# Start-up order: input loads moved between queues, staged admission of the first weight pieces, and the place of the sum-of-squares product in each first quad

A Trainium2 kernel in raw Bass, reviewed for correctness before it was run.

## The reference

~~~python
import jax, jax.numpy as jnp
from jax import lax
import numpy as np
D_MODEL = 1024
BATCH = 1
SEQ = 512
DEPTH = 2
D_MIX = D_MODEL
D_RNN = D_MIX // 2
D_RET = D_MIX - D_RNN
N_RNN_BLOCKS = 8
RNN_BLOCK = D_RNN // N_RNN_BLOCKS
CONV_WIDTH = 4
LRU_C = 8.0
N_RET_HEADS = 4
RET_HEAD_DIM = D_RET // N_RET_HEADS
CHUNK = 128
ROPE_BASE = 10000.0
D_FF = 2816
EPS = 1e-6
IN_SPLITS = [D_RNN, D_RNN, D_RET, D_RET, D_RET, D_RET]
D_IN = sum(IN_SPLITS)
kernel_name = 'hymba_rglru_retention_macaron'
def rmsnorm(x, g):
    xf = x.astype(jnp.float32)
    y = xf * lax.rsqrt(jnp.mean(xf * xf, axis=-1, keepdims=True) + EPS)
    return (y * g.astype(jnp.float32)).astype(x.dtype)
def head_rmsnorm(y):
    yf = y.astype(jnp.float32)
    return yf * lax.rsqrt(jnp.mean(yf * yf, axis=-1, keepdims=True) + EPS)
def swiglu(x, w_in, w_out):
    gate, up = jnp.split(x @ w_in, 2, axis=-1)
    return (jax.nn.silu(gate) * up) @ w_out
def causal_dwconv(x, w, b):
    seq = x.shape[1]
    k_taps = w.shape[0]
    xp = jnp.pad(x, ((0, 0), (k_taps - 1, 0), (0, 0)))
    y = xp[:, 0:seq] * w[0]
    for k in range(1, k_taps):
        y = y + xp[:, k:k + seq] * w[k]
    return y + b
def rg_lru(x, gate_a_w, gate_a_b, gate_x_w, gate_x_b, lam):
    bsz, seq, ch = x.shape
    xh = x.reshape(bsz, seq, N_RNN_BLOCKS, RNN_BLOCK)
    r_gate = jax.nn.sigmoid(jnp.einsum('bshi,hij->bshj', xh, gate_a_w).reshape(bsz, seq, ch) + gate_a_b).astype(jnp.float32)
    i_gate = jax.nn.sigmoid(jnp.einsum('bshi,hij->bshj', xh, gate_x_w).reshape(bsz, seq, ch) + gate_x_b).astype(jnp.float32)
    log_a = -LRU_C * r_gate * jax.nn.softplus(-lam.astype(jnp.float32))
    a = jnp.exp(log_a)
    u = jnp.sqrt(-jnp.expm1(2.0 * log_a)) * (i_gate * x.astype(jnp.float32))
    def combine(left, right):
        a1, b1 = left
        a2, b2 = right
        return a1 * a2, a2 * b1 + b2
    _, h = lax.associative_scan(combine, (a, u), axis=1)
    return h.astype(x.dtype)
def rotary(t, positions):
    half = t.shape[-1] // 2
    inv_freq = ROPE_BASE ** (-jnp.arange(half, dtype=jnp.float32) / half)
    ang = positions.astype(jnp.float32)[..., None] * inv_freq
    cos = jnp.cos(ang)[:, :, None, :]
    sin = jnp.sin(ang)[:, :, None, :]
    t1 = t[..., :half].astype(jnp.float32)
    t2 = t[..., half:].astype(jnp.float32)
    return jnp.concatenate([t1 * cos - t2 * sin, t1 * sin + t2 * cos], axis=-1).astype(t.dtype)
def chunkwise_retention(q, k, v, positions):
    bsz, seq, n_heads, dh = q.shape
    n_chunks = seq // CHUNK
    q = rotary(q, positions)
    k = rotary(k, positions) * (dh ** -0.5)
    log_gamma = jnp.log1p(-(2.0 ** (-5.0 - jnp.arange(n_heads, dtype=jnp.float32))))
    idx = jnp.arange(CHUNK, dtype=jnp.float32)
    rel = idx[:, None] - idx[None, :]
    decay = jnp.where(rel >= 0, jnp.exp(jnp.maximum(rel, 0.0)[None] * log_gamma[:, None, None]), 0.0)
    xi = jnp.exp((idx + 1.0)[None, :] * log_gamma[:, None])
    zeta = jnp.exp((CHUNK - 1.0 - idx)[None, :] * log_gamma[:, None])
    chunk_decay = jnp.exp(CHUNK * log_gamma)
    qc = q.reshape(bsz, n_chunks, CHUNK, n_heads, dh)
    kc = k.reshape(bsz, n_chunks, CHUNK, n_heads, dh)
    vc = v.reshape(bsz, n_chunks, CHUNK, n_heads, dh)
    scores = jnp.einsum('bnchd,bnmhd->bnhcm', qc, kc) * decay
    inner = jnp.einsum('bnhcm,bnmhe->bnche', scores, vc)
    kv = jnp.einsum('bnmhd,bnmhe,hm->nbhde', kc, vc, zeta)
    def step(state, kv_i):
        return chunk_decay[None, :, None, None] * state + kv_i, state
    _, prev = lax.scan(step, jnp.zeros(kv.shape[1:], kv.dtype), kv)
    cross = jnp.einsum('bnchd,nbhde->bnche', qc, prev) * xi.T[None, None, :, :, None]
    return (inner + cross).reshape(bsz, seq, n_heads, dh)
def setup_inputs(seed: int = 0) -> dict:
    key = jax.random.key(seed)
    ks = jax.random.split(key, 24)
    f32 = jnp.float32
    L = DEPTH
    def nrm(k, shape, scale):
        return jax.random.normal(k, shape, f32) * scale
    u = jax.random.uniform(ks[12], (L, D_RNN), f32, minval=0.9, maxval=0.999)
    a_base = u ** (1.0 / LRU_C)
    lru_lambda = jnp.log(a_base) - jnp.log1p(-a_base)
    offsets = jax.random.randint(ks[20], (BATCH, 1), 0, 4096, dtype=jnp.int32)
    positions = offsets + jnp.arange(SEQ, dtype=jnp.int32)[None, :]
    return {
        'x': nrm(ks[0], (BATCH, SEQ, D_MODEL), 1.0),
        'positions': positions,
        'norm_ffn1': 1.0 + nrm(ks[1], (L, D_MODEL), 0.02),
        'w_ffn1_in': nrm(ks[2], (L, D_MODEL, 2 * D_FF), D_MODEL ** -0.5),
        'w_ffn1_out': nrm(ks[3], (L, D_FF, D_MODEL), D_FF ** -0.5),
        'norm_mix': 1.0 + nrm(ks[4], (L, D_MODEL), 0.02),
        'w_in': nrm(ks[5], (L, D_MODEL, D_IN), D_MODEL ** -0.5),
        'conv_w': nrm(ks[6], (L, CONV_WIDTH, D_RNN), CONV_WIDTH ** -0.5),
        'conv_b': nrm(ks[7], (L, D_RNN), 0.01),
        'gate_a_w': nrm(ks[8], (L, N_RNN_BLOCKS, RNN_BLOCK, RNN_BLOCK), RNN_BLOCK ** -0.5),
        'gate_a_b': nrm(ks[9], (L, D_RNN), 0.01),
        'gate_x_w': nrm(ks[10], (L, N_RNN_BLOCKS, RNN_BLOCK, RNN_BLOCK), RNN_BLOCK ** -0.5),
        'gate_x_b': nrm(ks[11], (L, D_RNN), 0.01),
        'lru_lambda': lru_lambda,
        'w_out': nrm(ks[13], (L, D_MIX, D_MODEL), D_MIX ** -0.5),
        'norm_ffn2': 1.0 + nrm(ks[14], (L, D_MODEL), 0.02),
        'w_ffn2_in': nrm(ks[15], (L, D_MODEL, 2 * D_FF), D_MODEL ** -0.5),
        'w_ffn2_out': nrm(ks[16], (L, D_FF, D_MODEL), D_FF ** -0.5),
        'norm_final': 1.0 + nrm(ks[17], (D_MODEL,), 0.02),
    }
def reference(x, positions, norm_ffn1, w_ffn1_in, w_ffn1_out, norm_mix, w_in, conv_w, conv_b,
              gate_a_w, gate_a_b, gate_x_w, gate_x_b, lru_lambda, w_out, norm_ffn2,
              w_ffn2_in, w_ffn2_out, norm_final):
    bsz, seq, _ = x.shape
    split_idx = [int(s) for s in np.cumsum(IN_SPLITS)[:-1]]
    for l in range(DEPTH):
        x = x + 0.5 * swiglu(rmsnorm(x, norm_ffn1[l]), w_ffn1_in[l], w_ffn1_out[l])
        h = rmsnorm(x, norm_mix[l])
        proj = h @ w_in[l]
        rnn_x, rnn_gate, q, k, v, g = jnp.split(proj, split_idx, axis=-1)
        rnn_x = causal_dwconv(rnn_x, conv_w[l], conv_b[l])
        rnn_y = rg_lru(rnn_x, gate_a_w[l], gate_a_b[l], gate_x_w[l], gate_x_b[l], lru_lambda[l])
        rnn_y = rnn_y * jax.nn.gelu(rnn_gate)
        heads = (bsz, seq, N_RET_HEADS, RET_HEAD_DIM)
        ret = chunkwise_retention(q.reshape(heads), k.reshape(heads), v.reshape(heads), positions)
        ret_y = head_rmsnorm(ret).reshape(bsz, seq, D_RET).astype(x.dtype) * jax.nn.silu(g)
        x = x + jnp.concatenate([rnn_y, ret_y], axis=-1) @ w_out[l]
        x = x + 0.5 * swiglu(rmsnorm(x, norm_ffn2[l]), w_ffn2_in[l], w_ffn2_out[l])
    return rmsnorm(x, norm_final)
_drawn_inputs = setup_inputs
def setup_inputs(seed=0):
    import zlib
    import numpy as np
    out = dict(_drawn_inputs(seed))
    spreads = {}
    factors = {'norm_ffn1': 3.651,
     'gate_a_b': 64.0,
     'gate_x_b': 64.0,
     'norm_ffn2': 18.48,
     'norm_final': 23.674,
     'norm_mix': 7.62,
     'conv_b': 6.991}
    for name, (base, spread) in spreads.items():
        noise = np.random.default_rng([zlib.crc32(name.encode()), seed]).standard_normal(out[name].shape)
        drawn = base * np.exp(spread * noise) if base else spread * noise
        out[name] = __import__('jax').numpy.asarray(drawn.astype(out[name].dtype))
    for name, factor in factors.items():
        out[name] = (out[name] * factor).astype(out[name].dtype)
    return out
~~~

## The kernel before

This version passed the check below.

Parts that the change does not touch are left out, as marked.

~~~python
from contextlib import ExitStack
import concourse.bass as bass
from concourse import mybir
F32 = mybir.dt.float32
F32R = mybir.dt.float32r
I32 = mybir.dt.int32
ALU = mybir.AluOpType
ACT = mybir.ActivationFunctionType
P = 128
T = 512
D = 1024
DEPTH = 2
FF = 2816
HEADS = 4
DH = 128
LRU_C = 8.0
EPS = 1e-6
KC = D // P
FC = FF // P
TC = T // P
RC = 4
RING = 4
PIECE = KC
DOWN = (6, 6, 5, 5)
assert sum(DOWN) == FC
UP_Q, DOWN_Q, PROJ_Q, MERGE_Q = 2 * FC // RING, KC, 6, KC // RING
FFN_Q, MIX_Q = UP_Q + DOWN_Q, PROJ_Q + MERGE_Q
LAYER_Q = 2 * FFN_Q + MIX_Q
FFN_AT = (0, FFN_Q + MIX_Q)
MIX_AT = FFN_Q
FFN_O, MIX_O = RING * UP_Q + KC, RING * PROJ_Q + KC
LAYER_O = 2 * FFN_O + MIX_O
FFN_O_AT = (0, FFN_O + MIX_O)
MIX_O_AT = FFN_O
NORMS = 3 * DEPTH + 1
NORM_OF_FFN = (0, 2)
NORM_OF_MIX = 1
YS = HEADS + RC
G_AT = 0
CONV_W_AT = G_AT + NORMS * KC
CONV_B_AT = CONV_W_AT + DEPTH * 4 * RC
GATE_A_B_AT = CONV_B_AT + DEPTH * RC
GATE_X_B_AT = GATE_A_B_AT + DEPTH * RC
LAM_AT = GATE_X_B_AT + DEPTH * RC
FREQ_AT = LAM_AT + DEPTH * RC
NPAR = FREQ_AT + 1
TAPS = 4
TWO_PI_UNIT = 10 ** 36
TWO_PI_UNITS = 6283185307179586476925286766559005768
TWO_PI = TWO_PI_UNITS / TWO_PI_UNIT
PI_BELOW = 3.1415925
TURN = 2048.0
ROUND = 1.5 * 2.0 ** 23
# ... lines 54 to 60 left out
TURN_PARTS = two_pi_parts()
TRIG_STEPS = 20
def build(nc, xT, positions, params, w_up, w_down, w_proj, w_merge, gates, decay, eye, out):
    ctx = ExitStack()
    with ctx:
        def sb(name, shape, dt=F32):
            return ctx.enter_context(nc.sbuf_tensor(name, shape, dt))
        def sem(name):
            return ctx.enter_context(nc.semaphore(name))
# ... lines 70 to 81 left out
        sin = sb("sin", [P, T])
        angle = sb("angle", [P, T])
        par = sb("par", [P, NPAR])
        ones = sb("ones", [P, P])
        ident = sb("ident", [P, P])
        eps = sb("eps", [P, 1])
        one = sb("one", [P, 1])
        half_pi = sb("half_pi", [P, 1])
# ... lines 90 to 93 left out
        h_hi = hidden.enter_context(nc.sbuf_tensor("h_hi", [P, FC, T], F32R))
        h_lo = hidden.enter_context(nc.sbuf_tensor("h_lo", [P, FC, T], F32R))
# ... lines 96 to 123 left out
        banks = [ctx.enter_context(nc.psum_tensor(f"out{b}", [P, T], F32)) for b in range(RING)]
        ps_a = ctx.enter_context(nc.psum_tensor("ps_a", [P, T], F32))
        ps_b = ctx.enter_context(nc.psum_tensor("ps_b", [P, T], F32))
        ps_ret = ctx.enter_context(nc.psum_tensor("ps_ret", [P, T], F32))
        ps_sum = ctx.enter_context(nc.psum_tensor("ps_sum", [P, T], F32))
# ... lines 129 to 131 left out
        SCORES_BEFORE = {0: 1, 2: 2, 1: 4, 3: 4}
        x_loaded = [sem(f"x_loaded{m}") for m in range(KC)]
        par_loaded = sem("par_loaded")
        pos_loaded = sem("pos_loaded")
        eye_loaded = sem("eye_loaded")
        mix_loaded = sem("mix_loaded")
        w_loaded = [sem(f"w_loaded{s}") for s in range(RING)]
        out_stored = sem("out_stored")
        w_hi_done = sem("w_hi_done")
        w_split = sem("w_split")
        piece_used = sem("piece_used")
        out_read = sem("out_read")
# ... lines 144 to 148 left out
        trig_done = sem("trig_done")
        xg_hi_done = sem("xg_hi_done")
        xg_ready = sem("xg_ready")
        sq_done = sem("sq_done")
        sumsq_step = sem("sumsq_step")
        sum_done = sem("sum_done")
        root_done = sem("root_done")
        rms_done = sem("rms_done")
        silu_done = sem("silu_done")
        h_done = sem("h_done")
        h_hi_done = sem("h_hi_done")
        h_ready = sem("h_ready")
        tables_scaled = sem("tables_scaled")
        pad_done = sem("pad_done")
        gate_w_ready = sem("gate_w_ready")
        conv0_done = sem("conv0_done")
        conv_step = sem("conv_step")
        gates_done = sem("gates_done")
        sigmoid_done = sem("sigmoid_done")
        decay_step = sem("decay_step")
        ix_done = sem("ix_done")
        mult_sq_done = sem("mult_sq_done")
        mult_done = sem("mult_done")
        u_done = sem("u_done")
        scan_done = sem("scan_done")
        rot_step = sem("rot_step")
        qk_ready = sem("qk_ready")
        scores_done = sem("scores_done")
        probs_ready = sem("probs_ready")
        turned_done = sem("turned_done")
        v_tok_ready = sem("v_tok_ready")
        ret_done = sem("ret_done")
        ret_sq_done = sem("ret_sq_done")
        head_sum_done = sem("head_sum_done")
        head_root_done = sem("head_root_done")
        head_rms_done = sem("head_rms_done")
        ret_read = sem("ret_read")
        y_done = sem("y_done")
        y_hi_done = sem("y_hi_done")
        y_ready = sem("y_ready")
        g_silu_done = sem("g_silu_done")
        gelu_done = sem("gelu_done")
        final_done = sem("final_done")
        def piece(l, quad, s):
            return l * (LAYER_Q * RING) + quad * RING + s
        def used(n):
            return n + 1 + RING
        def read(o):
            return o + 1 + RING
        def after(count):
            return count + 1
        def norm_index(l, which):
            return l * 3 + which
        def g_col(j, m):
            return par[:, bass.ds(G_AT + j * KC + m, 1)]
        def chan(at, l, c):
            return par[:, bass.ds(at + l * RC + c, 1)]
        def f32(ap):
            return ap.bitcast(F32)
        block = ctx.enter_context(nc.Block())
        X_BY_SP, X_BY_ACT, X_BY_POOL = (1,), (0, 2, 3), (4, 5, 6, 7)
        def load_x(eng, m):
            eng.dma_start(x[:, m, :], xT[m]).then_inc(x_loaded[m], 16)
        @block.sync
        def _(sp):
            def load(l, quad, s, blocks, src):
                sp.wait_ge(w_split, piece(l, quad, s) + 1)
                sp.dma_start(raw[:, s, 0:blocks, :].rearrange("p j n -> p (j n)"), src)\
                  .then_inc(w_loaded[s], 16)
            def ffn(l, a):
                with sp.Fori(0, UP_Q) as i:
                    for s in range(RING):
                        load(l, FFN_AT[a] + i, s, PIECE, w_up[a][l, i, s])
                with sp.Fori(0, DOWN_Q) as m:
                    at = 0
                    for s in range(RING):
                        load(l, FFN_AT[a] + UP_Q + m, s, DOWN[s],
                             w_down[a][l, m, :, at * P:(at + DOWN[s]) * P])
                        at += DOWN[s]
            for m in X_BY_SP:
                load_x(sp, m)
            with sp.Fori(0, DEPTH) as l:
                ffn(l, 0)
                with sp.Fori(0, PROJ_Q) as i:
                    for s in range(RING):
                        load(l, MIX_AT + i, s, PIECE, w_proj[l, i, s])
                with sp.Fori(0, MERGE_Q) as i:
                    for s in range(RING):
                        load(l, MIX_AT + PROJ_Q + i, s, PIECE, w_merge[l, i, s])
                ffn(l, 1)
            for m in range(KC):
                sp.wait_ge(final_done, m + 1)
                sp.dma_start(out[m], x[:, m, :]).then_inc(out_stored, 16)
            sp.wait_ge(out_stored, 16 * KC)
        @block.gpsimd
        def _(pool):
            pool.memset(one[:], 1.0).then_inc(w_hi_done, 1)
            pool.memset(eps[:], EPS).then_inc(w_split, RING)
            for m in X_BY_POOL:
                load_x(pool, m)
            pool.dma_start(angle[:].bitcast(I32), positions).then_inc(pos_loaded, 16)
            pool.dma_start(ident[:], eye).then_inc(eye_loaded, 16)
            hi_value = pool.alloc_register("hi_value")
            def split(l, quad, s, blocks):
                n = piece(l, quad, s)
                src = raw[:, s, 0:blocks, :].rearrange("p j n -> p (j n)")
                hi = w_hi[:, s, 0:blocks, :].rearrange("p j n -> p (j n)")
                lo = w_lo[:, s, 0:blocks, :].rearrange("p j n -> p (j n)")
                pool.wait_ge(w_loaded[s], (l * LAYER_Q + quad + 1) * 16)
                pool.wait_ge(piece_used, n + 1)
                pool.reg_add(hi_value, pool.snap(n + 1), 1)
                pool.tensor_scalar(hi, src, 1.0, 0.0, ALU.mult, ALU.add).then_inc(w_hi_done, 1)
                pool.wait_ge(w_hi_done, hi_value)
                pool.tensor_tensor(lo, src, f32(hi), ALU.subtract).then_inc(w_split, 1)
            def phase(l, first_quad, quads, blocks):
                with pool.Fori(0, quads) as i:
                    for s in range(RING):
                        split(l, first_quad + i, s, blocks[s])
            with pool.Fori(0, DEPTH) as l:
                phase(l, FFN_AT[0], UP_Q, [PIECE] * RING)
                phase(l, FFN_AT[0] + UP_Q, DOWN_Q, DOWN)
                phase(l, MIX_AT, MIX_Q, [PIECE] * RING)
                phase(l, FFN_AT[1], UP_Q, [PIECE] * RING)
                phase(l, FFN_AT[1] + UP_Q, DOWN_Q, DOWN)
        @block.tensor
        def _(pe):
            pe.sem_inc(piece_used, RING)
            def product(l, quad, s, blocks, rhs_hi, rhs_lo, bank, start, stop, ready=None):
                n = piece(l, quad, s)
                pe.wait_ge(w_split, n + 1 + RING)
                for j, (slot_block, chunk) in enumerate(blocks):
                    if ready:
                        ready(j)
                    hi, lo = w_hi[:, s, slot_block, :], w_lo[:, s, slot_block, :]
                    first, last = start and j == 0, stop and j == len(blocks) - 1
                    pe.matmul(bank[:], hi, rhs_hi[:, chunk, :], start=first, stop=False)
                    pe.matmul(bank[:], hi, rhs_lo[:, chunk, :], start=False, stop=False)
                    mm = pe.matmul(bank[:], lo, rhs_hi[:, chunk, :], start=False, stop=last)
                mm.then_inc(piece_used, 1)
            all_chunks = [(j, j) for j in range(KC)]
            def x_product(l, quad, s, o, ready=None):
                pe.wait_ge(out_read, o + 1)
                product(l, quad, s, all_chunks, xg_hi, xg_lo, banks[s], True, True, ready)
            def sum_squares(j):
                pe.wait_ge(sumsq_step, (KC + 1) * (j + 1))
                pe.matmul(ps_sum[:], ones[:], sumsq[:], start=True, stop=True).then_inc(sum_done, 1)
            def first_quad(l, quad, o, j):
                def chunk_ready(kc):
                    pe.wait_ge(xg_ready, KC * j + kc + 1)
                x_product(l, quad, 0, o, chunk_ready)
                sum_squares(j)
                for s in range(1, RING):
                    x_product(l, quad, s, o + s)
            def ffn(l, a):
                quad, o, j = FFN_AT[a], l * LAYER_O + FFN_O_AT[a], norm_index(l, NORM_OF_FFN[a])
                first_quad(l, quad, o, j)
                with pe.Fori(1, UP_Q) as i:
                    for s in range(RING):
                        x_product(l, quad + i, s, o + i * RING + s)
                h_base = l * (2 * FC) + a * FC
                with pe.Fori(0, DOWN_Q // RING) as i:
                    for b in range(RING):
                        pe.wait_ge(out_read, o + RING * UP_Q + i * RING + b + 1)
                        at = 0
                        for s in range(RING):
                            def hidden_ready(j, at=at):
                                if at + j == 0:
                                    pe.wait_ge(h_ready, after(h_base + FC - 2))
                                elif at + j >= FC - 2:
                                    pe.wait_ge(h_ready, after(h_base + at + j + 1))
                            product(l, quad + UP_Q + i * RING + b, s,
                                    [(jj, at + jj) for jj in range(DOWN[s])], h_hi, h_lo,
                                    banks[b], s == 0, s == RING - 1, hidden_ready)
                            at += DOWN[s]
            def head_sum(l, h):
                pe.wait_ge(ret_sq_done, l * HEADS + h + 1)
                pe.matmul(ps_sum[:], ones[:], square[:], start=True, stop=True)\
                  .then_inc(head_sum_done, 1)
            def head_step(l, h, tail):
                quad, o = MIX_AT + 1 + h, l * LAYER_O + MIX_O_AT + (1 + h) * RING
                x_product(l, quad, 0, o)
                if tail:
                    head_sum(l, h - 1)
                x_product(l, quad, 1, o + 1)
                pe.wait_ge(gate_w_ready, l * RC + h + 1)
                pe.wait_ge(conv_step, l * (3 * RC) + h * 3 + 3)
                for n in range(2):
                    pe.matmul(ps_pair[n][:], gate_now[:, n, :], xc[:], start=True, stop=True)\
                      .then_inc(gates_done, 1)
                x_product(l, quad, 2, o + 2)
                pe.wait_ge(qk_ready, after((l * HEADS + h) * 2 + 2))
                pe.wait_ge(sigmoid_done, (l * RC + h) * 2 + 2)
                pe.wait_ge(ret_read, after(l * HEADS + h))
                for j, place in scores_in:
                    pe.matmul(place, k[:, j * P:(j + 1) * P],
                              q[:, j * P:T], start=True, stop=True).then_inc(scores_done, 1)
                pe.wait_ge(out_read, read(o + 2))
                pe.wait_ge(eye_loaded, 16)
                if tail:
                    pe.wait_ge(head_root_done, l * HEADS + h)
                for j in range(TC):
                    tr = pe.transpose(ps_sum[:, j * P:(j + 1) * P], vT[:, j * P:(j + 1) * P], ident[:])
                tr.then_inc(turned_done, 1)
                x_product(l, quad, 3, o + 3)
                pe.wait_ge(v_tok_ready, l * HEADS + h + 1)
                pe.wait_ge(probs_ready, (l * HEADS + h) * TC + TC)
                at = 0
                for j in range(TC):
                    mm = pe.matmul(ps_ret[:, j * P:T], v_tok[:, j, :], probs[:, at:at + T - j * P],
                                   start=j == 0, stop=j == TC - 1)
                    at += T - j * P
                mm.then_inc(ret_done, 1)
            def mix(l):
# ... lines 362 to 364 left out
                with pe.Fori(1, HEADS) as h:
                    head_step(l, h, True)
                x_product(l, quad + PROJ_Q - 1, 0, o + RING * (PROJ_Q - 1))
                head_sum(l, HEADS - 1)
                for s in range(1, RING):
                    x_product(l, quad + PROJ_Q - 1, s, o + RING * (PROJ_Q - 1) + s)
                order = [RC, RC + 1, RC + 2, 0, RC + 3, 1, 2, 3]
                with pe.Fori(0, MERGE_Q) as i:
# ... lines 373 to 386 left out
        def _(act):
            act.dma_start(par[:], params).then_inc(par_loaded, 16)
            for m in X_BY_ACT:
                load_x(act, m)
            def xg_high(j, m):
                act.activation(xg_hi[:, m, :], x[:, m, :], ACT.Identity, scale=g_col(j, m))\
# ... lines 393 to 399 left out
            def root(j):
                act.wait_ge(sum_done, j + 1)
                act.activation(square[:], ps_sum[:], ACT.Sqrt, scale=1.0 / D, bias=eps[:])\
                   .then_inc(root_done, 1)
            def up(l, a):
# ... lines 405 to 422 left out
            def head_root(l, h):
                act.wait_ge(head_sum_done, l * HEADS + h + 1)
                act.activation(head_rms[:], ps_sum[:], ACT.Sqrt, scale=1.0 / DH, bias=eps[:])\
                   .then_inc(head_root_done, 1)
            def y_high(l, nth, chunk, y=yv):
                act.wait_ge(y_done, l * YS + nth + 1)
                act.activation(y_hi[:, chunk, :], y[:], ACT.Copy).then_inc(y_hi_done, 1)
            def head_step(l, h, tail):
                if tail:
                    head_square(l, h - 1)
                act.wait_ge(out_read, read(l * LAYER_O + MIX_O_AT + h))
                act.activation(xc[:], xr[:, h, TAPS - 1:], ACT.Identity,
                               scale=par[:, bass.ds(CONV_W_AT + (l * TAPS + TAPS - 1) * RC + h, 1)],
                               bias=chan(CONV_B_AT, l, h)).then_inc(conv0_done, 1)
                if tail:
                    head_root(l, h - 1)
                    y_high(l, h - 1, RC + h - 1)
                act.wait_ge(scan_done, after(l * RC + h))
                act.wait_ge(gates_done, (l * RC + h) * 2 + 1)
                act.activation(r_gate[:], ps_a[:], ACT.Sigmoid, bias=chan(GATE_A_B_AT, l, h))\
                   .then_inc(sigmoid_done, 1)
                act.wait_ge(gates_done, (l * RC + h) * 2 + 2)
                act.activation(i_gate[:], ps_b[:], ACT.Sigmoid, bias=chan(GATE_X_B_AT, l, h))\
                   .then_inc(sigmoid_done, 1)
                act.wait_ge(sigmoid_done, (l * RC + h) * 2 + 1)
                act.activation(a_dec[:], r_gate[:], ACT.Exp, scale=lru_neg[:, bass.ds(l * RC + h, 1)])\
                   .then_inc(decay_step, 1)
                act.activation(a_mult[:], r_gate[:], ACT.Tanh, scale=lru_pos[:, bass.ds(l * RC + h, 1)])\
                   .then_inc(decay_step, 1)
                act.wait_ge(decay_step, (l * RC + h) * 3 + 2)
                act.activation(r_gate[:], a_dec[:], ACT.Square).then_inc(decay_step, 1)
                act.wait_ge(turned_done, l * HEADS + h + 1)
                act.activation(v_tok[:].rearrange("p j n -> p (j n)"), ps_sum[:], ACT.Copy)\
                   .then_inc(v_tok_ready, 1)
                act.wait_ge(mult_sq_done, l * RC + h + 1)
                act.activation(a_mult[:], a_mult[:], ACT.Sqrt).then_inc(mult_done, 1)
                act.wait_ge(out_read, read(l * LAYER_O + MIX_O_AT + (1 + h) * RING + 3))
                act.activation(g_silu[:], g_silu[:], ACT.Silu).then_inc(g_silu_done, 1)
            def gelu(l, c):
                act.wait_ge(out_read, read(l * LAYER_O + MIX_O_AT + RING * (PROJ_Q - 1) + c))
                act.activation(gelu_in[c][:], gelu_in[c][:], ACT.Gelu_apprx_tanh)\
                   .then_inc(gelu_done, 1)
            def mix(l):
                act.wait_ge(piece_used, used(piece(l, MIX_AT - 1, RING - 1)))
                act.dma_start(dec[:], decay).then_inc(mix_loaded, 16)
                act.dma_start(gate_w[:], gates[l]).then_inc(mix_loaded, 16)
                root(norm_index(l, NORM_OF_MIX))
                head_step(l, 0, False)
                with act.Fori(1, HEADS) as h:
                    head_step(l, h, True)
                head_square(l, HEADS - 1)
                gelu(l, 0)
                y_high(l, HEADS - 1, 0, y_buffer[0])
                head_root(l, HEADS - 1)
                gelu(l, 1)
                y_high(l, HEADS, RC + HEADS - 1)
                y_high(l, HEADS + 1, 1, y_buffer[1])
                for c in range(2, RC):
                    gelu(l, c)
                    y_high(l, HEADS + c, c, y_buffer[c])
                x_updates(norm_index(l, NORM_OF_MIX) + 1, l * LAYER_O + MIX_O_AT + RING * PROJ_Q)
            act.wait_ge(par_loaded, 16)
            for m in range(KC):
                act.wait_ge(x_loaded[m], 16)
                xg_high(0, m)
            for m in range(KC):
                act.activation(first_square[m][:], x[:, m, :], ACT.Square).then_inc(sq_done, 1)
            act.wait_ge(soft_step, 1)
            act.activation(soft[:, 1, :], soft[:, 0, :], ACT.Exp, scale=-1.0).then_inc(soft_exp, 1)
            act.wait_ge(consts, 2)
            with act.Fori(0, DEPTH) as l:
                up(l, 0)
                trig(l)
                x_updates(norm_index(l, NORM_OF_FFN[0]) + 1, l * LAYER_O + FFN_O_AT[0] + RING * UP_Q)
                mix(l)
                up(l, 1)
                x_updates(norm_index(l, NORM_OF_FFN[1]) + 1, l * LAYER_O + FFN_O_AT[1] + RING * UP_Q)
            root(NORMS - 1)
        @block.vector
        def _(dve):
            for credit in (h_ready, qk_ready, scan_done, ret_read, y_ready):
                dve.sem_inc(credit, 1)
            dve.memset(ones[:], 1.0).then_inc(consts, 1)
            dve.memset(half_pi[:], TWO_PI / 4).then_inc(consts, 1)
            dve.memset(sumsq[:], 0.0).then_inc(sumsq_step, 1)
            dve.memset(tmp1[:], 0.0).then_inc(out_read, RING)
            def clear_sum():
                dve.memset(sumsq[:], 0.0).then_inc(sumsq_step, 1)
            def norm_prep(j, m):
                add_square(j, m, square)
                xg_low(j, m)
            def add_square(j, m, x_squared):
                dve.wait_ge(sq_done, KC * j + m + 1)
                dve.wait_ge(sumsq_step, (KC + 1) * j + m + 1)
                dve.tensor_tensor(sumsq[:], sumsq[:], x_squared[:], ALU.add).then_inc(sumsq_step, 1)
            def xg_low(j, m):
                dve.wait_ge(xg_hi_done, KC * j + m + 1)
                dve.scalar_tensor_tensor(xg_lo[:, m, :], x[:, m, :], g_col(j, m), f32(xg_hi[:, m, :]),
                                         ALU.mult, ALU.subtract).then_inc(xg_ready, 1)
            def factor(j):
                dve.wait_ge(root_done, j + 1)
                dve.reciprocal(rms[:], square[:]).then_inc(rms_done, 1)
            def residual(l, quad, last_slot, o, j, m, bank, scale):
                dve.wait_ge(piece_used, used(piece(l, quad, last_slot)))
                dve.scalar_tensor_tensor(x[:, m, :], bank[:], scale, x[:, m, :], ALU.mult, ALU.add)\
                   .then_inc(out_read, 1)
                norm_prep(j, m)
            def ffn(l, a):
                quad, o, j = FFN_AT[a], l * LAYER_O + FFN_O_AT[a], norm_index(l, NORM_OF_FFN[a])
                base = l * (2 * FC) + a * FC
                factor(j)
                with dve.Fori(0, UP_Q) as i:
                    for b in range(2):
                        f = i * 2 + b
                        dve.wait_ge(rms_done, j + 1)
                        dve.wait_ge(piece_used, used(piece(l, quad + i, 2 * b)))
                        dve.tensor_tensor(tmp0[:], banks[2 * b][:], rms[:], ALU.mult)\
                           .then_inc(out_read, 1)
                        dve.wait_ge(h_ready, after(base + f))
                        dve.wait_ge(piece_used, used(piece(l, quad + i, 2 * b + 1)))
                        dve.tensor_tensor(tmp1[:], banks[2 * b + 1][:], rms[:], ALU.mult)\
                           .then_inc(out_read, 1)
                        dve.wait_ge(silu_done, base + f + 1)
                        dve.wait_ge(out_read, read(o + i * RING + 2 * b + 1))
                        dve.tensor_tensor(tmp1[:], tmp0[:], tmp1[:], ALU.mult).then_inc(h_done, 1)
                        dve.wait_ge(h_hi_done, base + f + 1)
# ... lines 549 to 558 left out
            def trig(l):
# ... lines 560 to 566 left out
                dve.wait_ge(h_ready, after(l * (2 * FC) + FC))
                did(dve.tensor_scalar(n[:], angle[:], 1 / TWO_PI, ROUND, ALU.mult, ALU.add))
                did(dve.tensor_scalar(n[:], n[:], -ROUND, None, ALU.add))
                did(dve.tensor_scalar(n_hi[:], n[:], 1 / TURN, ROUND, ALU.mult, ALU.add))
                did(dve.tensor_scalar(n_hi[:], n_hi[:], -ROUND, None, ALU.add))
                did(dve.scalar_tensor_tensor(n[:], n_hi[:], -TURN, n[:], ALU.mult, ALU.add))
                src = angle
                for part in TURN_PARTS:
                    for count, size in ((n_hi, TURN), (n, 1.0)):
# ... lines 576 to 645 left out
                   .then_inc(scan_done, 1)
                dve.wait_ge(piece_used, used(piece(l, quad, 3)))
                dve.tensor_tensor(g_silu[:], banks[3][:], rms[:], ALU.mult).then_inc(out_read, 1)
            def gate_out(l, c):
                dve.wait_ge(piece_used, used(piece(l, MIX_AT + PROJ_Q - 1, c)))
                dve.wait_ge(scan_done, after(l * RC + RC))
                if c >= 2:
                    dve.wait_ge(y_done, l * YS + y_nth[c - 2] + 1)
                dve.tensor_tensor(gelu_in[c][:], banks[c][:], rms[:], ALU.mult).then_inc(out_read, 1)
            def rnn_out(l, c):
                dve.wait_ge(gelu_done, l * RC + c + 1)
                dve.wait_ge(y_ready, after(l * YS + y_buffer_reads[c]))
                dve.tensor_tensor(y_buffer[c][:], gelu_in[c][:], xr[:, c, 0:T], ALU.mult)\
                   .then_inc(y_done, 1)
            def rnn_low(l, c):
                dve.wait_ge(y_done, l * YS + y_nth[c] + 1)
                y_low(l, y_nth[c], c, y_buffer[c])
            def mix(l):
                quad, o, j = MIX_AT, l * LAYER_O + MIX_O_AT, norm_index(l, NORM_OF_MIX)
                factor(j)
                dve.wait_ge(rms_done, j + 1)
                dve.wait_ge(trig_done, 3 * (l + 1))
                dve.tensor_tensor(cos_r[:], cos[:], rms[:], ALU.mult).then_inc(tables_scaled, 1)
                dve.tensor_tensor(sin_r[:], sin[:], rms[:], ALU.mult).then_inc(tables_scaled, 1)
                dve.memset(xr[:, :, 0:TAPS - 1], 0.0).then_inc(pad_done, 1)
                for c in range(RC):
                    dve.wait_ge(piece_used, used(piece(l, quad, c)))
                    dve.tensor_tensor(xr[:, c, TAPS - 1:], banks[c][:], rms[:], ALU.mult)\
                       .then_inc(out_read, 1)
                dve.wait_ge(pad_done, l + 1)
                dve.wait_ge(tables_scaled, 2 * (l + 1))
                dve.wait_ge(mix_loaded, 32 * (l + 1))
                head_step(l, 0, False)
                with dve.Fori(1, HEADS) as h:
                    head_step(l, h, True)
                gate_out(l, 0)
                rnn_out(l, 0)
                rnn_low(l, 0)
                head_factor(l, HEADS - 1)
                gate_out(l, 1)
                head_out(l, HEADS - 1, l * YS + HEADS)
                rnn_out(l, 1)
                y_low(l, HEADS, RC + HEADS - 1)
                rnn_low(l, 1)
                for c in range(2, RC):
                    gate_out(l, c)
                    rnn_out(l, c)
                    rnn_low(l, c)
                clear_sum()
                with dve.Fori(0, MERGE_Q) as i:
                    for b in range(RING):
                        residual(l, quad + PROJ_Q + i, b, o + RING * (PROJ_Q + i) + b,
                                 j + 1, i * RING + b, banks[b], 1.0)
            lam = par[:, LAM_AT:LAM_AT + DEPTH * RC]
            magnitude, expo, series, s2 = (soft[:, i, :] for i in range(4))
            step = [0]
            def did(ins):
                ins.then_inc(soft_step, 1)
                step[0] += 1
                dve.wait_ge(soft_step, step[0])
            dve.wait_ge(par_loaded, 16)
            did(dve.scalar_tensor_tensor(magnitude, lam, -1.0, lam, ALU.mult, ALU.max))
            for m in range(KC):
                xg_low(0, m)
            for m in range(KC):
                add_square(0, m, first_square[m])
            dve.wait_ge(soft_exp, 1)
            did(dve.tensor_scalar(magnitude, expo, 2.0, None, ALU.add))
            did(dve.reciprocal(magnitude, magnitude))
            did(dve.tensor_tensor(expo, expo, magnitude, ALU.mult))
            did(dve.tensor_tensor(s2, expo, expo, ALU.mult))
            did(dve.tensor_scalar(series, s2, 1.0 / 17, None, ALU.mult))
            for odd in (15, 13, 11, 9, 7, 5, 3):
                did(dve.scalar_tensor_tensor(series, series, 1.0 / odd, s2, ALU.add, ALU.mult))
            did(dve.scalar_tensor_tensor(series, series, 1.0, expo, ALU.add, ALU.mult))
            did(dve.tensor_scalar(magnitude, lam, -1.0, 0.0, ALU.mult, ALU.max))
            did(dve.scalar_tensor_tensor(series, series, 2.0, magnitude, ALU.mult, ALU.add))
            did(dve.tensor_scalar(lru_pos[:], series, LRU_C, None, ALU.mult))
            did(dve.tensor_scalar(lru_neg[:], series, -LRU_C, None, ALU.mult))
            dve.wait_ge(pos_loaded, 16)
            dve.tensor_copy(tmp0[:], angle[:].bitcast(I32)).then_inc(angle_step, 1)
            dve.wait_ge(angle_step, 1)
            dve.tensor_scalar(angle[:], tmp0[:], par[:, FREQ_AT:FREQ_AT + 1], None, ALU.mult)\
               .then_inc(angle_step, 1)
            dve.wait_ge(angle_step, 2)
            with dve.Fori(0, DEPTH) as l:
                ffn(l, 0)
                mix(l)
                ffn(l, 1)
            factor(NORMS - 1)
            dve.wait_ge(rms_done, NORMS)
            for m in range(KC):
                dve.scalar_tensor_tensor(x[:, m, :], x[:, m, :], g_col(NORMS - 1, m), rms[:],
                                         ALU.mult, ALU.mult).then_inc(final_done, 1)
def kernel(**inputs):
    import numpy as _np
    import concourse.bacc as _bacc
    from concourse import mybir as _mybir
    from concourse.bass_utils import run_bass_kernel_spmd as _run
    a = {name: _np.asarray(value) for name, value in inputs.items()}
    def chunks(v):
        return _np.moveaxis(v.reshape(-1, P), -1, 0)
    def up_pieces(w):
        w = w.reshape(DEPTH, KC, P, 2, FC, P)
        return w.transpose(0, 4, 3, 2, 1, 5).reshape(DEPTH, UP_Q, RING, P, KC * P)
    def down_pieces(w):
        return w.reshape(DEPTH, FC, P, KC, P).transpose(0, 3, 2, 1, 4).reshape(DEPTH, KC, P, FF)
    def proj_pieces(w):
        w = w.reshape(DEPTH, KC, P, 6, RC, P)
        by_chunk = w.transpose(0, 3, 4, 2, 1, 5)
        heads = by_chunk[:, 2:6].transpose(0, 2, 1, 3, 4, 5)
        order = _np.concatenate([by_chunk[:, 0:1], heads, by_chunk[:, 1:2]], axis=1)
        return order.reshape(DEPTH, PROJ_Q, RING, P, KC * P)
    def merge_pieces(w):
        return w.reshape(DEPTH, KC, P, KC, P).transpose(0, 3, 2, 1, 4)\
                .reshape(DEPTH, MERGE_Q, RING, P, KC * P)
    norms = _np.concatenate([_np.stack([a["norm_ffn1"], a["norm_mix"], a["norm_ffn2"]], axis=1)
                             .reshape(-1, D), a["norm_final"].reshape(1, D)])
    freq = (10000.0 ** (-_np.arange(DH // 2) / (DH // 2))).astype(_np.float32)
    params = _np.concatenate([
        chunks(norms), chunks(a["conv_w"]), chunks(a["conv_b"]), chunks(a["gate_a_b"]),
        chunks(a["gate_x_b"]), chunks(a["lru_lambda"]), _np.concatenate([freq, freq])[:, None]],
        axis=1)
    half = P // 2
    gates = _np.zeros((DEPTH, P, 2, RC, P), a["gate_a_w"].dtype)
# ... lines 771 to 779 left out
    arrays = {
        "in_x": a["x"].reshape(T, KC, P).transpose(1, 2, 0),
        "in_positions": _np.repeat(a["positions"].reshape(1, T), P, axis=0),
        "in_params": params,
        "in_up0": up_pieces(a["w_ffn1_in"]),
# ... lines 785 to 790 left out
        "in_decay": decay.astype(_np.float32),
        "in_eye": _np.eye(P, dtype=_np.float32),
    }
    arrays = {name: _np.ascontiguousarray(v) for name, v in arrays.items()}
    nc = _bacc.Bacc("TRN2", target_bir_lowering=False, num_devices=1)
    t = {name: nc.dram_tensor(name, v.shape, _mybir.dt.from_np(v.dtype), kind="ExternalInput").ap()
         for name, v in arrays.items()}
    out = nc.dram_tensor("out_x", (KC, P, T), _mybir.dt.float32, kind="ExternalOutput").ap()
# ... lines 799 to 805 left out
~~~

## The change

The change shortens the time before the first matmuls. The x chunks get the DMA engines first: only the first weight piece is admitted at once, the second after the first low part of x, and the other two after all eight, using credits on `w_split` that Vector now gives in place of Pool's single grant of four. The positions and identity loads move to the ScalarE queue behind the first `xg_high` pass, and all early x chunks are loaded by ScalarE and Pool. In each first quad TensorE runs a second weight product before the sum-of-squares matmul, so that it has work while the squares are added up.

~~~diff
--- before.py
+++ after.py
@@ -205,9 +205,9 @@
             return par[:, bass.ds(at + l * RC + c, 1)]
         def f32(ap):
             return ap.bitcast(F32)
         block = ctx.enter_context(nc.Block())
-        X_BY_SP, X_BY_ACT, X_BY_POOL = (1,), (0, 2, 3), (4, 5, 6, 7)
+        X_BY_ACT, X_BY_POOL = (0, 1, 2, 3), (4, 5, 6, 7)
         def load_x(eng, m):
             eng.dma_start(x[:, m, :], xT[m]).then_inc(x_loaded[m], 16)
         @block.sync
         def _(sp):
@@ -224,10 +224,8 @@
                     for s in range(RING):
                         load(l, FFN_AT[a] + UP_Q + m, s, DOWN[s],
                              w_down[a][l, m, :, at * P:(at + DOWN[s]) * P])
                         at += DOWN[s]
-            for m in X_BY_SP:
-                load_x(sp, m)
             with sp.Fori(0, DEPTH) as l:
                 ffn(l, 0)
                 with sp.Fori(0, PROJ_Q) as i:
                     for s in range(RING):
@@ -242,13 +240,11 @@
             sp.wait_ge(out_stored, 16 * KC)
         @block.gpsimd
         def _(pool):
             pool.memset(one[:], 1.0).then_inc(w_hi_done, 1)
-            pool.memset(eps[:], EPS).then_inc(w_split, RING)
+            pool.memset(eps[:], EPS).then_inc(w_split, 1)
             for m in X_BY_POOL:
                 load_x(pool, m)
-            pool.dma_start(angle[:].bitcast(I32), positions).then_inc(pos_loaded, 16)
-            pool.dma_start(ident[:], eye).then_inc(eye_loaded, 16)
             hi_value = pool.alloc_register("hi_value")
             def split(l, quad, s, blocks):
                 n = piece(l, quad, s)
                 src = raw[:, s, 0:blocks, :].rearrange("p j n -> p (j n)")
@@ -295,10 +291,11 @@
             def first_quad(l, quad, o, j):
                 def chunk_ready(kc):
                     pe.wait_ge(xg_ready, KC * j + kc + 1)
                 x_product(l, quad, 0, o, chunk_ready)
+                x_product(l, quad, 1, o + 1)
                 sum_squares(j)
-                for s in range(1, RING):
+                for s in range(2, RING):
                     x_product(l, quad, s, o + s)
             def ffn(l, a):
                 quad, o, j = FFN_AT[a], l * LAYER_O + FFN_O_AT[a], norm_index(l, NORM_OF_FFN[a])
                 first_quad(l, quad, o, j)
@@ -484,8 +481,10 @@
             act.wait_ge(par_loaded, 16)
             for m in range(KC):
                 act.wait_ge(x_loaded[m], 16)
                 xg_high(0, m)
+            act.dma_start(angle[:].bitcast(I32), positions).then_inc(pos_loaded, 16)
+            act.dma_start(ident[:], eye).then_inc(eye_loaded, 16)
             for m in range(KC):
                 act.activation(first_square[m][:], x[:, m, :], ACT.Square).then_inc(sq_done, 1)
             act.wait_ge(soft_step, 1)
             act.activation(soft[:, 1, :], soft[:, 0, :], ACT.Exp, scale=-1.0).then_inc(soft_exp, 1)
@@ -702,12 +701,16 @@
             def did(ins):
                 ins.then_inc(soft_step, 1)
                 step[0] += 1
                 dve.wait_ge(soft_step, step[0])
+            SECOND_PIECE_BEHIND = 1
             dve.wait_ge(par_loaded, 16)
             did(dve.scalar_tensor_tensor(magnitude, lam, -1.0, lam, ALU.mult, ALU.max))
             for m in range(KC):
+                if m == SECOND_PIECE_BEHIND:
+                    dve.sem_inc(w_split, 1)
                 xg_low(0, m)
+            dve.sem_inc(w_split, RING - 2)
             for m in range(KC):
                 add_square(0, m, first_square[m])
             dve.wait_ge(soft_exp, 1)
             did(dve.tensor_scalar(magnitude, expo, 2.0, None, ALU.add))
~~~

## The check

The check is the build for the chip, then a run in the instruction-level simulator with its race detector on. The run must end, and the outputs must be finite and agree with the reference within bounds. The ways it can end:

A. it passes
B. a data race: two accesses to the same memory (SBUF, PSUM or DRAM) that nothing orders, a PSUM bank conflict among them
C. a semaphore race: a wait that different increments can meet, or an increment or clear that is not ordered with a wait and can change what the wait sees
D. deadlock or hang: instructions wait on each other for ever, whether the build finds the cycle, the simulator stops, or the run times out
E. NaN or inf turns up in an output or on the way
F. wrong values: finite, but they differ from the reference by more than the check allows
G. a read of memory that was never written or still holds another tile's data, or an access out of bounds
H. the build refuses the kernel: no space, an operand or instruction that the hardware rules do not allow, or a check of the builder such as low-precision accumulation
I. the chip stops the program with an error

## The review, before the run

**`w_split` (highest risk).** Before, only Pool raised it: 4 at the `eps` memset, then 1 per split. Value v therefore named one point in Pool's stream. Now three sources raise it:
- Pool's memset (`then_inc(w_split, 1)`, here E) and Pool's splits S0, S1, and so on.
- Vector's `dve.sem_inc(w_split, 1)` before `xg_low(0, 1)`, here D1.
- Vector's `dve.sem_inc(w_split, RING - 2)` after that loop, worth 2, here D2.

*Totals.* 1 + 1 + 2 = 4, so the steady state keeps the offset that `pe.wait_ge(w_split, n + 1 + RING)` expects.

*Values.* Credits never exceed 4, so a value of n+5 proves n+1 splits. SP's reload of a slot (piece n+4 waits for n+5) and TensorE's read of piece n are both safe in value. No premature read or overwrite of `raw`, `w_hi` or `w_lo` follows.

*Ordering of the increments.* SP's load of piece 1 waits for `w_split` ≥ 2. E + D1 meets it, and so does E + S0.
- S0 waits only for `w_loaded[0]`, `piece_used` and Pool's own `w_hi_done`.
- D1 waits for `par_loaded`, `soft_step` and the first `xg_hi_done`.
- Nothing orders S0 against D1.

The wait for 3 (piece 2) is met by E + D1 + S0 or by E + S0 + S1. TensorE's first wait for 5 is met by E + D1 + D2 + S0, or by E + S0..S3 with no Vector credit, since `piece_used` starts at 4 and lets four splits run. The increments come from two unordered engines and several waits can be met by different sets of them.

Every other semaphore whose increments are visible has one incrementing engine, or DMAs waited for in full (`mix_loaded` at 32, `out_stored` at 16·KC). Start credits are given by the engine that later raises the semaphore: `piece_used` by TensorE, `out_read` and `h_ready` by Vector. This is the only departure, and a race detector that follows semaphores would object to it.

**Deadlock.** Vector reaches both `sem_inc` lines after waiting only on `par_loaded`, its own `soft_step` and ScalarE's `xg_hi_done`. ScalarE's first pass needs only `par_loaded` and `x_loaded`. Neither needs TensorE or a weight, so all credits arrive. Closed.

**First quad.** `x_product(l, quad, 1, o + 1)` needs `out_read` ≥ o+2, so output o−3 must have been read. The first product has already waited for all eight `xg_ready` of this norm, and Vector emits those after its residual reads. Bank 1 is therefore free before `factor(j)`, and moving `sum_squares(j)` closes no cycle. `ps_sum` is a separate bank. `sumsq` is cleared only after Vector has passed `factor(j)`, hence after `sum_done`. Closed.

**x loads.** Chunk 1 moves to ScalarE's list. The two tuples cover 0..7 once, each with its own `x_loaded[m]`. Closed.

**`angle` and `ident`.** ScalarE issues both DMAs. Vector waits for `pos_loaded` ≥ 16 and TensorE for `eye_loaded` ≥ 16. Each is an ordinary tensor, and the plain same-width copies suit the ScalarE queue. Closed.

**`eps` and `one`.** ScalarE reads `eps` after `sum_done`, which follows TensorE's wait for 5. Any set reaching 5 contains E and S0. S0 follows `one` through `w_hi_done`. Safe in value, though a clock-based proof now runs through the mixed semaphore.

**Numerics, shapes, space.** The arithmetic, the accumulation flags and the allocations are unchanged.

**Least trust:** SP's wait for `w_split` ≥ 2, which Vector's D1 or Pool's S0 can meet. The counting is harmless, so the kernel passes only if the detector accepts a semaphore raised by two unordered engines.

Chances: A 22, B 4, C 69, D 2, E 0, F 1, G 1, H 1, I 0.

Forecast: C.

## The result

The version failed with a semaphore race.

~~~text
SemaphoreRace: DVE (I-3350) increments semaphore 118:w_split from 2 to 3 and is not ordered after SP (I-4638)'s wait for it >= 1, which can be met by Pool (I-383) (incremented it to 1) and also by this update: on hardware the wait may pass after either.
~~~

## The repair

A later version passed the same check. Against the failing version:

~~~diff
--- before.py
+++ after.py
@@ -200,30 +200,33 @@
         def norm_index(l, which):
             return l * 3 + which
         def g_col(j, m):
             return par[:, bass.ds(G_AT + j * KC + m, 1)]
         def chan(at, l, c):
             return par[:, bass.ds(at + l * RC + c, 1)]
         def f32(ap):
             return ap.bitcast(F32)
         block = ctx.enter_context(nc.Block())
+        X_BEFORE_PIECE = {1: 1, 2: 5, 3: 7}
         X_BY_ACT, X_BY_POOL = (0, 1, 2, 3), (4, 5, 6, 7)
         def load_x(eng, m):
             eng.dma_start(x[:, m, :], xT[m]).then_inc(x_loaded[m], 16)
         @block.sync
         def _(sp):
             def load(l, quad, s, blocks, src):
                 sp.wait_ge(w_split, piece(l, quad, s) + 1)
                 sp.dma_start(raw[:, s, 0:blocks, :].rearrange("p j n -> p (j n)"), src)\
                   .then_inc(w_loaded[s], 16)
             def ffn(l, a):
                 with sp.Fori(0, UP_Q) as i:
                     for s in range(RING):
+                        if a == 0 and s > 0:
+                            sp.wait_ge(x_loaded[X_BEFORE_PIECE[s]], 16)
                         load(l, FFN_AT[a] + i, s, PIECE, w_up[a][l, i, s])
                 with sp.Fori(0, DOWN_Q) as m:
                     at = 0
                     for s in range(RING):
                         load(l, FFN_AT[a] + UP_Q + m, s, DOWN[s],
                              w_down[a][l, m, :, at * P:(at + DOWN[s]) * P])
                         at += DOWN[s]
             with sp.Fori(0, DEPTH) as l:
                 ffn(l, 0)
@@ -235,19 +238,19 @@
                         load(l, MIX_AT + PROJ_Q + i, s, PIECE, w_merge[l, i, s])
                 ffn(l, 1)
             for m in range(KC):
                 sp.wait_ge(final_done, m + 1)
                 sp.dma_start(out[m], x[:, m, :]).then_inc(out_stored, 16)
             sp.wait_ge(out_stored, 16 * KC)
         @block.gpsimd
         def _(pool):
             pool.memset(one[:], 1.0).then_inc(w_hi_done, 1)
-            pool.memset(eps[:], EPS).then_inc(w_split, 1)
+            pool.memset(eps[:], EPS).then_inc(w_split, RING)
             for m in X_BY_POOL:
                 load_x(pool, m)
             hi_value = pool.alloc_register("hi_value")
             def split(l, quad, s, blocks):
                 n = piece(l, quad, s)
                 src = raw[:, s, 0:blocks, :].rearrange("p j n -> p (j n)")
                 hi = w_hi[:, s, 0:blocks, :].rearrange("p j n -> p (j n)")
                 lo = w_lo[:, s, 0:blocks, :].rearrange("p j n -> p (j n)")
                 pool.wait_ge(w_loaded[s], (l * LAYER_Q + quad + 1) * 16)
@@ -696,26 +699,22 @@
                         residual(l, quad + PROJ_Q + i, b, o + RING * (PROJ_Q + i) + b,
                                  j + 1, i * RING + b, banks[b], 1.0)
             lam = par[:, LAM_AT:LAM_AT + DEPTH * RC]
             magnitude, expo, series, s2 = (soft[:, i, :] for i in range(4))
             step = [0]
             def did(ins):
                 ins.then_inc(soft_step, 1)
                 step[0] += 1
                 dve.wait_ge(soft_step, step[0])
-            SECOND_PIECE_BEHIND = 1
             dve.wait_ge(par_loaded, 16)
             did(dve.scalar_tensor_tensor(magnitude, lam, -1.0, lam, ALU.mult, ALU.max))
             for m in range(KC):
-                if m == SECOND_PIECE_BEHIND:
-                    dve.sem_inc(w_split, 1)
                 xg_low(0, m)
-            dve.sem_inc(w_split, RING - 2)
             for m in range(KC):
                 add_square(0, m, first_square[m])
             dve.wait_ge(soft_exp, 1)
             did(dve.tensor_scalar(magnitude, expo, 2.0, None, ALU.add))
             did(dve.reciprocal(magnitude, magnitude))
             did(dve.tensor_tensor(expo, expo, magnitude, ALU.mult))
             did(dve.tensor_tensor(s2, expo, expo, ALU.mult))
             did(dve.tensor_scalar(series, s2, 1.0 / 17, None, ALU.mult))
             for odd in (15, 13, 11, 9, 7, 5, 3):
~~~

## Which parts matter

Each of these was run through the same check:

- only the part of the repair at lines 209 to 209 (from `X_BY_ACT, X_BY_POOL = (0, 1, 2, 3), (4, 5, 6, 7)`) of the failing version: failed with a semaphore race, as before
- only the part of the repair at lines 244 to 244 (from `pool.memset(eps[:], EPS).then_inc(w_split, 1)`) of the failing version: failed with a semaphore race, as before
- only the part of the repair at lines 709 to 712 (from `if m == SECOND_PIECE_BEHIND:`) of the failing version: deadlocked ("DeadlockException: Deadlock detected! / simulate(): machine quiescent with 40 timeline(s) still parked — deadlock: /   core 0 I-2776: parked on DeviceAcquire { device: Engine { engine: PE, component: WAIT_STAGE }, role: OTHER, parts: DeviceParts { mask: 65535, mode: 0 } }")
- the repair without its part at lines 221 to 221 (from `load(l, FFN_AT[a] + i, s, PIECE, w_up[a][l, i, s])`) of the failing version: passed the check
- the repair without its part at lines 244 to 244 (from `pool.memset(eps[:], EPS).then_inc(w_split, 1)`) of the failing version: deadlocked ("DeadlockException: Deadlock detected! / simulate(): machine quiescent with 40 timeline(s) still parked — deadlock: /   core 0 I-2779: parked on DeviceAcquire { device: Engine { engine: PE, component: WAIT_STAGE }, role: OTHER, parts: DeviceParts { mask: 65535, mode: 0 } }")
- the repair without its part at lines 705 to 705 (from `SECOND_PIECE_BEHIND = 1`) of the failing version: passed the check

## Why

**The fault.** `w_split` is raised by two engines whose first increments nothing orders against each other. Pool raises it at `pool.memset(eps[:], EPS).then_inc(w_split, 1)` and once per split. Vector raises it at `dve.sem_inc(w_split, 1)`, inside the `xg_low` loop, and at `dve.sem_inc(w_split, RING - 2)` after that loop.

**The message.** SP's first weight load is `load(0, 0, 0)`, with `sp.wait_ge(w_split, piece(l, quad, s) + 1)`, a wait for 1. It can be met by Pool's memset, which took the semaphore from 0 to 1. It can equally be met by Vector's first credit, should that come first.

In the code as written, Vector's only increment by one is `dve.sem_inc(w_split, 1)`. If that is the reported update, the value of 2 before it was Pool's memset plus Pool's first split, and the credit made it 3. That split does come after SP's wait, through the load and `w_loaded[0]`. Vector, however, waits on nothing from Pool or SP on the way to its credit. It waits on `par_loaded`, on its own `soft_step` and on ScalarE's `xg_hi_done`. So no edge places the credit after SP's wait, whatever the order in this run, and the tool reports that.

In the version before the change the same semaphore rose by `RING` and then by one per split, all from Pool, so each value named one point in one stream.

**What the repair does.** Two parts remove the fault, and both are needed.
- The part at 709 to 712 takes out Vector's increments. Alone it deadlocks. Pool then supplies 1 credit and 368 splits (`DEPTH * LAYER_Q * RING`), 369 in all, while TensorE's wait `n + 1 + RING` for the last piece, n = 367, is 372. By that count piece 365 is the first that cannot be met.
- The part at 244 gives Pool's memset its `RING` again. Alone it still races, because Vector's increments remain.

With both, every increment of `w_split` comes from Pool in program order. That cures the race at its source. The repair without its part at 244 deadlocks for the same missing credits.

**What is beside the point.** The part at 209 alone changes nothing. The repair passes without the `sp.wait_ge(x_loaded[X_BEFORE_PIECE[s]], 16)` lines at 221, and without the removal of `SECOND_PIECE_BEHIND = 1` at 705. The waits on `x_loaded` put back the staging of the first pieces by means of waits instead of increments. The move of `sum_squares(j)`, the move of chunk 1 to ScalarE and the two DMAs moved there all stay in the passing version.

**Not settled.** The message shows only the first objection. Whether others would follow it, for instance over `dve.sem_inc(w_split, RING - 2)` or the waits for 2 and 5, was not run. If the builder carries out an increment by 2 in two steps, the reported update could belong to that line. Nor was a variant run in which Vector waits for Pool's memset before giving its credits.

## On a chip

By counting the code, probably only the checker objects: the credits never exceed 4, so a value of n + 5 still proves n + 1 splits, and the reported wait for 1 guards a slot of `raw` that nothing has yet used. On hardware the wait may pass after either increment, as the tool message says, which would change when pieces are admitted, not the data. No run on a chip is shown.

## The review in hindsight

The review was right, and the deciding step was to list who raises `w_split` and then to say "Nothing orders S0 against D1." Comparing this with the start credits of other semaphores, each given by the engine that later raises it, turned a harmless count into a forecast of C.

One small gap: it gave sets that meet the waits for 2, 3 and 5, and named SP's wait for 2 as the least trusted place. It skipped the wait for 1. The tool named that wait, which E alone or D1 alone can meet, and which is the simplest case of the same fault.

Its statement that the counting is harmless but that the detector might not accept two unordered engines fits the result.

## What to carry to other kernels

When start-up credits are moved from one engine to another, list every engine that raises the semaphore and ask, for each wait, whether increments from unordered engines could meet it. A correct total and safe data do not satisfy this check. To delay a consumer, consider a wait on a semaphore that already exists, as the repair does with `x_loaded`, instead of handing out credits from a second engine, and check that reaching the awaited value does not depend on that consumer. If credits are taken away in one place, count the last wait of the stream again: here 369 increments against a wait for 372 deadlocked.
